# A change to a kernel

A Trainium2 kernel in Tile for eight cores. Each change is traced through the code before it is run; then its result is given, and at the end why.

## The inputs

From the reference program:

~~~python
D_MODEL = 1024
BATCH = 1
SEQ = 256
DEPTH = 2
CHUNK = 64
EPS = 1e-6
PLE_DIM = 256
D_FF = 2816
FFN_RES = 0.5
N_EVEN = (DEPTH + 1) // 2
N_ODD = DEPTH // 2
GLA_HEADS = 4
GLA_V = D_MODEL // 2
GLA_DV = GLA_V // GLA_HEADS
GLA_QK = GLA_V // 2
GLA_DK = GLA_QK // GLA_HEADS
GLA_RANK = 16
GLA_GATE_TEMP = 16.0
LRU_WIDTH = D_MODEL // 2
LRU_BLOCKS = 8
LRU_BW = LRU_WIDTH // LRU_BLOCKS
CONV_W = 4
LRU_C = 8.0
MIX0_SPLITS = [int(c) for c in np.cumsum([GLA_QK, GLA_QK, GLA_V, GLA_V, GLA_RANK, LRU_WIDTH])]
MIX0_COLS = 2 * GLA_QK + 2 * GLA_V + GLA_RANK + 2 * LRU_WIDTH
MIX0_OUT = GLA_V + LRU_WIDTH
HG_DK = 128
HG_HEADS = D_MODEL // HG_DK
HG_DV = 128
HG_K = HG_HEADS * HG_DK
HG_V = HG_HEADS * HG_DV
MIX1_SPLITS = [HG_K, 2 * HG_K, 2 * HG_K + HG_V]
MIX1_COLS = 2 * HG_K + 2 * HG_V
kernel_name = 'hybrid_gla_rglru_hgrn2_macaron_ple'
~~~

The reference program's inputs, by name, type and shape, before any split over the cores:

~~~text
x: bfloat16 [1, 256, 1024]
p: bfloat16 [2, 1, 256, 256]
ffn_norm: bfloat16 [2, 2, 1024]
ffn_w1: bfloat16 [2, 2, 1024, 2816]
ffn_w3: bfloat16 [2, 2, 1024, 2816]
ffn_w2: bfloat16 [2, 2, 2816, 1024]
mix_norm: bfloat16 [2, 1024]
ple_norm: bfloat16 [2, 1024]
ple_proj: bfloat16 [2, 256, 1024]
ple_gate: bfloat16 [2, 1024, 1024]
final_norm: bfloat16 [1024]
m0_w_in: bfloat16 [1, 1024, 2576]
gla_gate_up: bfloat16 [1, 16, 256]
gla_gate_bias: bfloat16 [1, 256]
gla_head_norm: bfloat16 [1, 128]
lru_conv_w: bfloat16 [1, 4, 512]
lru_conv_b: bfloat16 [1, 512]
lru_wa: bfloat16 [1, 8, 64, 64]
lru_ba: bfloat16 [1, 512]
lru_wx: bfloat16 [1, 8, 64, 64]
lru_bx: bfloat16 [1, 512]
lru_lambda: bfloat16 [1, 512]
m0_w_out: bfloat16 [1, 1024, 1024]
m1_w_in: bfloat16 [1, 1024, 4096]
hgrn_lb_logits: bfloat16 [2, 1024]
hgrn_head_norm: bfloat16 [1, 128]
m1_w_out: bfloat16 [1, 1024, 1024]
~~~

## The kernel

This version passes the check below. Lines that stand in the diff are not repeated here, as marked.

~~~python
from concourse import mybir
import concourse.bass as bass
BF = mybir.dt.bfloat16
F32 = mybir.dt.float32
I32 = mybir.dt.int32
AF = mybir.ActivationFunctionType
OP = mybir.AluOpType
ALL = ("core_a", "core_b", "hbm")
# ... lines 9 to 14 stand in the diff
        "ffn_norm": (None, None, ALL),
        "ffn_w1": (None, None, None, ALL),
        "ffn_w3": (None, None, None, ALL),
        "ffn_w2": (None, None, ALL, None),
        "mix_norm": (None, ALL),
        "ple_norm": (None, ALL),
        "ple_proj": (None, None, ALL),
        "ple_gate": (None, None, ALL),
        "final_norm": (ALL,),
        "gla_gate_up": (None, None, ("core_a", "core_b")),
        "gla_gate_bias": (None, ("core_a", "core_b")),
        "gla_head_norm": (None, "hbm"),
        "lru_conv_w": (None, None, ALL),
        "lru_conv_b": (None, ALL),
        "lru_wa": (None, ALL, None, None),
        "lru_ba": (None, ALL),
        "lru_wx": (None, ALL, None, None),
        "lru_bx": (None, ALL),
        "lru_lambda": (None, ALL),
        "hgrn_lb_logits": (None, ALL),
        "m1_w_out": (None, ALL, None),
    }
def kernel(tc, ins, outs):
    nc = tc.nc
    with (
        tc.sbuf_pool(name="wp", bufs=1) as wp,
        tc.sbuf_pool(name="sb", bufs=2) as sb,
        tc.psum_pool(name="pp", bufs=1) as pp,
    ):
        Kernel(tc, nc, ins, outs, wp, sb, pp).run()
class Kernel:
    def __init__(self, tc, nc, ins, outs, wp, sb, pp):
        self.tc, self.nc, self.ins, self.outs = tc, nc, ins, outs
        self.wp, self.sb, self.pp = wp, sb, pp
    def bank(self, tag, bufs):
        return self.pp.tile([128, 512], F32, tag=tag, bufs=bufs, name=tag)
    def u(self):
        return self.bank("u", 3)
    def o(self):
        return self.bank("o", 2)
    def consts(self):
        nc, wp = self.nc, self.wp
        self.idf = wp.tile([128, 128], F32, name="idf")
        nc.gpsimd.memset(self.idf[:], 0.0)
        nc.gpsimd.affine_select(out=self.idf[:], in_=self.idf[:], compare_op=OP.not_equal, fill=1.0,
                                base=0, pattern=[[-1, 128]], channel_multiplier=1)
        self.idb = wp.tile([128, 128], BF, name="idb")
        nc.vector.tensor_copy(self.idb[:], self.idf[:])
        self.idh = wp.tile([128, 128], BF, name="idh")
        nc.vector.tensor_scalar_mul(self.idh[:], self.idf[:], 0.5)
        self.ones_b = wp.tile([128, 8], BF, name="ones_b")
# ... lines 66 to 71 stand in the diff
        nc, wp = self.nc, self.wp
        self.xl = wp.tile([128, 2, 128], BF, name="xl")
        nc.sync.dma_start(out=self.xl[:], in_=self.ins["x"][0].rearrange("(h p) d -> p h d", p=128))
        vr = wp.tile([40, 128], BF, name="vr")
        nc.vector.memset(vr[:], 0.0)
        i = self.ins
        q = nc.scalar
        q.dma_start(out=vr[0:4, :], in_=i["ffn_norm"][:, :, :].rearrange("a b d -> (a b) d"))
        q.dma_start(out=vr[4:6, :], in_=i["mix_norm"][:, :])
        q.dma_start(out=vr[6:8, :], in_=i["ple_norm"][:, :])
        q.dma_start(out=vr[8:9, :], in_=i["final_norm"][:].unsqueeze(0))
        q.dma_start(out=vr[9:11, :], in_=i["hgrn_lb_logits"][:, :])
        q.dma_start(out=vr[11:12, :], in_=i["hgrn_head_norm"][:, :])
        q.dma_start(out=vr[12:13, 0:64], in_=i["gla_head_norm"][:, :])
        q.dma_start(out=vr[13:17, 64:128], in_=i["lru_conv_w"][0])
        q.dma_start(out=vr[17:18, 64:128], in_=i["lru_conv_b"][:, :])
        q.dma_start(out=vr[18:19, 64:128], in_=i["lru_ba"][:, :])
        q.dma_start(out=vr[19:20, 64:128], in_=i["lru_bx"][:, :])
        q.dma_start(out=vr[20:21, 64:128], in_=i["lru_lambda"][:, :])
        self.vr = vr
    def vecs(self):
        nc, wp = self.nc, self.wp
        ps = self.o()
        nc.tensor.matmul(ps[:, 0:40], self.vr[:, :], self.idb[0:40, 0:40], start=True, stop=True)
        self.vc = wp.tile([128, 40], F32, name="vc")
        nc.vector.tensor_copy(self.vc[:], ps[:, 0:40])
        self.cols = dict(
            ffn=lambda l, s: self.vc[:, 2 * l + s:2 * l + s + 1],
            mix=lambda l: self.vc[:, 4 + l:5 + l],
# ... lines 101 to 124 stand in the diff
        pT = self.wp.tile([128, 2, 256], BF, name=f"pT{l}")
        ps = self.o()
        for k in range(2):
            for h in range(2):
                nc.tensor.matmul(ps[:, k * 256 + h * 128:k * 256 + h * 128 + 128],
                                 pl[:, h, k * 128:(k + 1) * 128], self.idb[:], start=True, stop=True)
        nc.vector.tensor_copy(pT[:].rearrange("p a b -> p (a b)"), ps[:])
        ps2 = self.o()
        for k in range(2):
            nc.tensor.matmul(ps2[:, 0:256], wj[:, k], pT[:, k], start=k == 0, stop=k == 1)
        pp_ = self.wp.tile([128, 256], F32, name=f"pp{l}")
        nc.vector.tensor_scalar_mul(pp_[:], ps2[:, 0:256], 0.5)
        return pp_
    def load_m1(self):
        nc, wp, ins = self.nc, self.wp, self.ins
        pid = self.pid
# ... lines 141 to 152 stand in the diff
        pid = self.pid
        head = pid >> 1
        half = pid & 1
        w = ins["m0_w_in"][0].rearrange("(k p) f -> p k f", p=128)
# ... lines 157 to 181 stand in the diff
        lT = wp.tile([16, 8, 128], BF, name="lT")
        for a in range(2):
            ps = self.o()
            for k in range(4):
                nc.tensor.matmul(ps[0:16, k * 128:(k + 1) * 128], m["wl"][:, a * 4 + k], self.idb[:], start=True, stop=True)
            nc.vector.tensor_copy(lT[:, a * 4:a * 4 + 4].rearrange("p a b -> p (a b)"), ps[0:16, :])
        ps = self.o()
        for k in range(8):
            nc.tensor.matmul(ps[:, k * 64:(k + 1) * 64], lT[:, k], m["up"][:], start=True, stop=True)
        nc.vector.tensor_copy(m["wt"][:, :, 192:256], ps[:].rearrange("p (k f) -> p k f", k=8))
        sm = wp.tile([128, 128], F32, name="sm")
        nc.vector.memset(sm[:], 1.0)
        nc.gpsimd.affine_select(out=sm[:], in_=sm[:], compare_op=OP.is_gt, fill=0.0, base=0,
                                pattern=[[-1, 128]], channel_multiplier=1)
        ind = wp.tile([128, 2], BF, name="ind")
        nc.vector.memset(ind[:], 0.0)
        nc.vector.memset(ind[0:64, 0:1], 1.0)
        nc.vector.memset(ind[64:128, 1:2], 1.0)
        m["ind"] = ind
        nc.vector.memset(sm[64:128, 0:64], 0.0)
        smb = wp.tile([128, 128], BF, name="smb")
        nc.vector.tensor_copy(smb[:], sm[:])
        m["sm"] = smb
        R = slice(64, 128)
        vc = self.vc
        lw = wp.tile([128, 4, 3, 128], BF, name="lw")
        nc.vector.memset(lw[R], 0.0)
        for j in range(4):
            cw = vc[R, 13 + j:14 + j]
            nc.vector.tensor_scalar_mul(lw[R, j, 0, 64:128], m["wa"][R, 0], cw)
            nc.vector.tensor_scalar_mul(lw[R, j, 1, 64:128], m["wa"][R, 1], cw)
            nc.vector.tensor_scalar_mul(lw[R, j, 2, 64:128], self.idf[R, 64:128], cw)
        m["lw"] = lw
        wz = wp.tile([128, 2, 128], BF, name="wz")
        nc.vector.memset(wz[R], 0.0)
        nc.vector.tensor_copy(wz[R, :, 64:128], m["wa"][R])
        cbb = wp.tile([128, 1], BF, name="cbb")
        nc.vector.tensor_copy(cbb[R], vc[R, 17:18])
        ps = self.o()
        nc.tensor.matmul(ps[:, 0:1], wz[R, 0], cbb[R], start=True, stop=True)
        nc.tensor.matmul(ps[:, 1:2], wz[R, 1], cbb[R], start=True, stop=True)
        bz = wp.tile([128, 2], F32, name="bz")
        nc.vector.tensor_add(bz[R], ps[R, 0:2], vc[R, 18:20])
        m["bz"] = bz
        t = wp.tile([128, 4], F32, name="lamt")
        lam = vc[R, 20:21]
        nc.vector.scalar_tensor_tensor(t[R, 0:1], lam, -1.0, lam, OP.mult, OP.min)
        nc.scalar.activation(t[R, 1:2], t[R, 0:1], AF.Exp)
        nc.scalar.activation(t[R, 1:2], t[R, 1:2], AF.Ln, bias=1.0)
# ... lines 231 to 237 stand in the diff
        S = wp.tile([64, 128], F32, name="S0")
        nc.vector.memset(S[:], 0.0)
        m["S"] = S
        cb = wp.tile([128, 3 + 256], BF, name="cbuf")
        nc.vector.memset(cb[R, 0:3], 0.0)
        m["cbuf"] = cb
        m["h"] = wp.tile([128, 256], F32, name="hs")
        m["hc"] = 0.0
    def prep_m1(self):
        nc, wp = self.nc, self.wp
        t = wp.tile([128, 4], F32, name="lbt")
        nc.vector.tensor_sub(t[:, 0:1], self.vc[:, 10:11], self.vc[:, 9:10])
        nc.scalar.activation(t[:, 1:2], t[:, 0:1], AF.Tanh, scale=0.5)
        nc.vector.tensor_scalar(t[:, 2:3], t[:, 1:2], 0.25, 0.75, OP.mult, OP.add)
        nc.vector.tensor_scalar(t[:, 3:4], t[:, 1:2], -0.25, 0.25, OP.mult, OP.add)
# ... lines 253 to 258 stand in the diff
        pay = sb.tile([128, H], BF, tag=f"pay{h}", name="pay")
# ... lines 260 to 293 stand in the diff
        ps = self.stb[h][:, 384:512]
        nc.tensor.matmul(ps[:, 0:H], rcol[:].to_broadcast([128, 128]), self.idf[:], start=True, stop=True, skip_group_check=True)
# ... lines 296 to 356 stand in the diff
        ops = []
        for b in range(2):
            ps = self.o()
            for dt in range(4):
# ... lines 361 to 442 stand in the diff
            for j in range(4):
                nc.tensor.matmul(pg[:, n * H:(n + 1) * H], lw[HI, j, n], cb[HI, h * H + j:h * H + j + H],
                                 start=j == 0, stop=j == 3)
# ... lines 446 to 475 stand in the diff
            nc.tensor.matmul(psf[:, 0:H], wf[:, k, 0:128], xg[:, k], start=k == 0, stop=k == 7)
# ... lines 477 to 487 stand in the diff
        nc.vector.tensor_scalar(f[:], f[:], m["c2"], m["c1"], OP.mult, OP.add)
# ... lines 489 to 495 stand in the diff
        nc.vector.tensor_mul(kd[:].rearrange("p (c t) -> p c t", c=2), kk[:].rearrange("p (c t) -> p c t", c=2), D[:, :, 1:65])
        vs = T("vs", [128, 128], BF)
        nc.scalar.activation(vs[:], psv[:, 0:128], AF.Copy, scale=rcol[:])
        qg = T("qg", [128, 2, H], F32)
        nc.vector.tensor_mul(qg[:], psq[:, 0:2 * H].rearrange("p (a b) -> p a b", a=2),
                             rb[:].unsqueeze(1).to_broadcast([128, 2, H]))
        q = T("qb", [128, H], BF)
# ... lines 503 to 535 stand in the diff
        sq = sb.tile([128, H], BF, tag=f"sq{h}", name="sq")
# ... lines 537 to 602 stand in the diff
~~~

## The check

Each version is built for the chip and then run in the instruction-level simulator with its race detector on. The run must end, and the outputs must be finite and agree with the reference within bounds. A version can fail by a data race, a semaphore race, a deadlock, NaN or inf, wrong values, a read of memory that it has not written, or a refusal by the build. The simulator fills memory that was never written with NaN and refuses most reads of bytes that still belong to an earlier tile. Tile gives a tile its slot at its first write; tiles of one tag take their slots in the order in which the code first writes them, while other ready work may be reordered; a deadlock over slots is found when the kernel is built. The race detector takes semaphore waits and drains, with what follows from them, as order. Queue order serves between TensorE's matmuls and transposes, except in the row-tile case below; on another engine it does not order a compute instruction's write after an earlier compute instruction's read, whatever the distance. It also counts as data races, when nothing orders them, two engines on one PSUM bank and 32-partition quadrant, reads included; two matmuls from different row tiles of one tiling mode into one bank and quadrant; and two Pool instructions in which different Q7 cores both read or both write the same 16 partitions, the cores being counted from each operand's start partition. A wait on an engine's compute instruction covers its earlier compute instructions. Most reads of SBUF or PSUM bytes last written under another tensor's name are refused, padding included.

## Change 1, to the kernel above

~~~diff
--- before.py
+++ after.py
@@ -9,6 +9,7 @@
 G = [list(range(8))]
 EPS = 1e-6
 H = 128
+MM = 58
 def input_shard_spec():
     return {
         "x": (None, None, ALL),
@@ -66,6 +67,8 @@
         nc.vector.memset(self.ones_b[:], 1.0)
         self.ones_f = wp.tile([128, 8], F32, name="ones_f")
         nc.vector.memset(self.ones_f[:], 1.0)
+        self.nhalf = wp.tile([128, 1], F32, name="nhalf")
+        nc.vector.memset(self.nhalf[:], -0.5)
         self.zeros = wp.tile([128, 64], F32, name="zeros")
         nc.vector.memset(self.zeros[:], 0.0)
     def load_x(self):
@@ -101,24 +104,44 @@
             ple=lambda l: self.vc[:, 6 + l:7 + l],
             fin=self.vc[:, 8:9],
         )
+    def piece(self, us, out, in_):
+        self.pieces.append((self.group, us, out, in_))
+    def feed(self, us, dep=None):
+        while self.pieces and us > 0.25:
+            us -= self.issue(dep)
+    def require(self, group):
+        while any(p[0] == group for p in self.pieces):
+            self.issue(None)
+    def issue(self, dep):
+        _, cost, out, in_ = self.pieces.pop(0)
+        d = self.nc.sync.dma_start(out=out, in_=in_)
+        if dep is not None:
+            self.tc.add_manual_dep(d.ins, dep.ins.name,
+                                   mybir.DependencyInfo(mybir.DependencyClass.Sync, mybir.DependencyReason.DATA),
+                                   reason="pace weight loads")
+        return cost
     def load_ffn(self, l, s):
-        nc, wp, ins = self.nc, self.wp, self.ins
+        wp, ins = self.wp, self.ins
         w1 = wp.tile([128, 8, 352], BF, name=f"w1_{l}{s}")
         w3 = wp.tile([128, 8, 352], BF, name=f"w3_{l}{s}")
         w2 = wp.tile([128, 3, 1024], BF, name=f"w2_{l}{s}")
-        nc.sync.dma_start(out=w1[:], in_=ins["ffn_w1"][l, s].rearrange("(k p) f -> p k f", p=128))
-        nc.sync.dma_start(out=w3[:], in_=ins["ffn_w3"][l, s].rearrange("(k p) f -> p k f", p=128))
-        nc.sync.dma_start(out=w2[:, 0:2], in_=ins["ffn_w2"][l, s, 0:256].rearrange("(k p) f -> p k f", p=128))
-        nc.sync.dma_start(out=w2[0:96, 2], in_=ins["ffn_w2"][l, s, 256:352])
+        s1 = ins["ffn_w1"][l, s].rearrange("(k p) f -> p k f", p=128)
+        s3 = ins["ffn_w3"][l, s].rearrange("(k p) f -> p k f", p=128)
+        for k in (0, 4):
+            self.piece(1.09, w1[:, k:k + 4], s1[:, k:k + 4])
+            self.piece(1.09, w3[:, k:k + 4], s3[:, k:k + 4])
+        for k in range(2):
+            self.piece(0.79, w2[:, k], ins["ffn_w2"][l, s, k * 128:(k + 1) * 128])
+        self.piece(0.6, w2[0:96, 2], ins["ffn_w2"][l, s, 256:352])
         return w1, w3, w2
     def load_ple(self, l):
-        nc, wp, ins = self.nc, self.wp, self.ins
+        wp, ins = self.wp, self.ins
         wg = wp.tile([128, 8, 128], BF, name=f"wg{l}")
-        nc.sync.dma_start(out=wg[:], in_=ins["ple_gate"][l].rearrange("(k p) f -> p k f", p=128))
+        self.piece(1.46, wg[:], ins["ple_gate"][l].rearrange("(k p) f -> p k f", p=128))
         wj = wp.tile([128, 2, 128], BF, name=f"wj{l}")
-        nc.sync.dma_start(out=wj[:], in_=ins["ple_proj"][l].rearrange("(k p) f -> p k f", p=128))
+        self.piece(0.36, wj[:], ins["ple_proj"][l].rearrange("(k p) f -> p k f", p=128))
         pl = wp.tile([128, 2, 256], BF, name=f"pl{l}")
-        nc.sync.dma_start(out=pl[:], in_=ins["p"][l, 0].rearrange("(h p) d -> p h d", p=128))
+        self.piece(0.36, pl[:], ins["p"][l, 0].rearrange("(h p) d -> p h d", p=128))
         return wg, wj, pl
     def prep_ple(self, l, wj, pl):
         nc = self.nc
@@ -141,12 +164,12 @@
         w = ins["m1_w_in"][0].rearrange("(k p) f -> p k f", p=128)
         wt = wp.tile([128, 8, 256], BF, name="m1wt")
         wf = wp.tile([128, 8, 384], BF, name="m1wf")
-        nc.sync.dma_start(out=wt[:, :, 0:128], in_=w[:, :, bass.ds(pid * 128 + 2048, 128)])
-        nc.sync.dma_start(out=wf[:, :, 0:128], in_=w[:, :, bass.ds(pid * 128 + 1024, 128)])
-        nc.sync.dma_start(out=wf[:, :, 128:256], in_=w[:, :, bass.ds(pid * 128, 128)])
-        nc.sync.dma_start(out=wf[:, :, 256:384], in_=w[:, :, bass.ds(pid * 128 + 3072, 128)])
+        self.piece(1.46, wt[:, :, 0:128], w[:, :, bass.ds(pid * 128 + 2048, 128)])
+        self.piece(1.46, wf[:, :, 0:128], w[:, :, bass.ds(pid * 128 + 1024, 128)])
+        self.piece(1.46, wf[:, :, 128:256], w[:, :, bass.ds(pid * 128, 128)])
+        self.piece(1.46, wf[:, :, 256:384], w[:, :, bass.ds(pid * 128 + 3072, 128)])
         wo = wp.tile([128, 1024], BF, name="m1wo")
-        nc.sync.dma_start(out=wo[:], in_=ins["m1_w_out"][0])
+        self.piece(1.46, wo[:], ins["m1_w_out"][0])
         return wt, wf, wo
     def load_m0(self):
         nc, wp, ins = self.nc, self.wp, self.ins
@@ -157,25 +180,24 @@
         wt = wp.tile([128, 8, 256], BF, name="m0wt")
         wf = wp.tile([128, 8, 256], BF, name="m0wf")
         wl = wp.tile([128, 8, 16], BF, name="m0wl")
-        d = nc.sync.dma_start
-        d(out=wl[:], in_=w[:, :, 1536:1552])
-        d(out=wt[:, :, 0:64], in_=w[:, :, bass.ds(pid * 64 + 512, 64)])
-        d(out=wt[:, :, 64:128], in_=w[:, :, bass.ds(head * 128 + (1 - half) * 64 + 512, 64)])
-        d(out=wt[:, :, 128:192], in_=w[:, :, bass.ds(head * 64 + 256, 64)])
-        d(out=wf[:, :, 0:64], in_=w[:, :, bass.ds(pid * 64 + 1024, 64)])
-        d(out=wf[:, :, 64:128], in_=w[:, :, bass.ds(pid * 64 + 2064, 64)])
-        d(out=wf[:, :, 128:192], in_=w[:, :, bass.ds(head * 64, 64)])
-        d(out=wf[:, :, 192:256], in_=w[:, :, bass.ds(pid * 64 + 1552, 64)])
+        self.piece(0.73, wl[:], w[:, :, 1536:1552])
+        self.piece(0.73, wt[:, :, 0:64], w[:, :, bass.ds(pid * 64 + 512, 64)])
+        self.piece(0.73, wt[:, :, 64:128], w[:, :, bass.ds(head * 128 + (1 - half) * 64 + 512, 64)])
+        self.piece(0.73, wt[:, :, 128:192], w[:, :, bass.ds(head * 64 + 256, 64)])
+        self.piece(0.73, wf[:, :, 0:64], w[:, :, bass.ds(pid * 64 + 1024, 64)])
+        self.piece(0.73, wf[:, :, 64:128], w[:, :, bass.ds(pid * 64 + 2064, 64)])
+        self.piece(0.73, wf[:, :, 128:192], w[:, :, bass.ds(head * 64, 64)])
+        self.piece(0.73, wf[:, :, 192:256], w[:, :, bass.ds(pid * 64 + 1552, 64)])
         wo = wp.tile([128, 1024], BF, name="m0wo")
-        d(out=wo[0:64], in_=ins["m0_w_out"][0, bass.ds(pid * 64, 64)])
-        d(out=wo[64:128], in_=ins["m0_w_out"][0, bass.ds(pid * 64 + 512, 64)])
+        self.piece(0.4, wo[0:64], ins["m0_w_out"][0, bass.ds(pid * 64, 64)])
+        self.piece(0.4, wo[64:128], ins["m0_w_out"][0, bass.ds(pid * 64 + 512, 64)])
         up = wp.tile([16, 64], BF, name="m0up")
-        d(out=up[:], in_=ins["gla_gate_up"][0])
+        self.piece(0.02, up[:], ins["gla_gate_up"][0])
         bb = wp.tile([128, 64], BF, name="m0bb")
-        d(out=bb[:], in_=ins["gla_gate_bias"][0].partition_broadcast(128))
+        self.piece(0.05, bb[:], ins["gla_gate_bias"][0].partition_broadcast(128))
         wa = wp.tile([128, 2, 64], BF, name="lruw")
-        d(out=wa[64:128, 0], in_=ins["lru_wa"][0, 0])
-        d(out=wa[64:128, 1], in_=ins["lru_wx"][0, 0])
+        self.piece(0.05, wa[64:128, 0], ins["lru_wa"][0, 0])
+        self.piece(0.05, wa[64:128, 1], ins["lru_wx"][0, 0])
         return dict(wt=wt, wf=wf, wl=wl, wo=wo, up=up, bb=bb, wa=wa)
     def prep_m0(self, m):
         nc, wp = self.nc, self.wp
@@ -231,7 +253,10 @@
         nc.vector.tensor_scalar(t[R, 2:3], lam, 0.0, None, OP.min)
         nc.vector.tensor_sub(t[R, 2:3], t[R, 2:3], t[R, 1:2])
         nc.vector.tensor_scalar_mul(t[R, 3:4], t[R, 2:3], 8.0)
+        l16 = wp.tile([128, 1], F32, name="l16")
+        nc.vector.tensor_scalar_mul(l16[R], t[R, 2:3], 16.0)
         m["l8"] = t[R, 3:4]
+        m["l16"] = l16[R]
         hn = wp.tile([128, 1], F32, name="hn8")
         nc.vector.tensor_scalar_mul(hn[:], vc[:, 12:13], 0.125)
         m["hn8"] = hn
@@ -253,6 +278,12 @@
         S = wp.tile([128, 128], F32, name="S1")
         nc.vector.memset(S[:], 0.0)
         return dict(c1=t[:, 2:3], c2=t[:, 3:4], S=S)
+    def stats_send(self, h, sq):
+        nc, sb = self.nc, self.sb
+        stp = self.stb[h][:, 128:256]
+        nc.tensor.matmul(stp[0:1, 0:H], self.ones_b[:, 0:1], sq[:], start=True, stop=True, skip_group_check=True)
+        sts = sb.tile([1, H], F32, tag=f"sts{h}", name="sts")
+        return sts, nc.vector.tensor_copy(sts[:], stp[0:1, 0:H])
     def post(self, h, gcol):
         nc, sb, tc = self.nc, self.sb, self.tc
         xr = self.xres[h]
@@ -260,34 +291,30 @@
         nc.vector.tensor_scalar_mul(pay[:], xr[:, 0:H], gcol)
         sq = sb.tile([128, H], BF, tag=f"sq{h}", name="sq")
         nc.scalar.activation(sq[:], xr[:, 0:H], AF.Square)
-        stp = self.stb[h][:, 128:256]
-        nc.tensor.matmul(stp[0:1, 0:H], self.ones_b[:, 0:1], sq[:], start=True, stop=True, skip_group_check=True)
-        sts = sb.tile([1, H], F32, tag=f"sts{h}", name="sts")
-        nc.vector.tensor_copy(sts[:], stp[0:1, 0:H])
         xg = sb.tile([128, 8, H], BF, tag=f"xg{h}", name="xg")
         ssr = sb.tile([8, H], F32, tag=f"ssr{h}", name="ssr")
-        with tc.collective(replica_groups=G, shared_outs=[xg[:], ssr[:]], sems=2, stream=f"s{h}") as cc:
+        with tc.collective(replica_groups=G, shared_outs=[xg[:]], sems=1, stream=f"g{h}") as cc:
             inc = cc.remote_dma_broadcast_einops(xg[:], pay[:], remote_sem=cc.sems[0], repeat="R p f -> S p R f")
-            inc2 = cc.remote_dma_broadcast_einops(ssr[:], sts[:], remote_sem=cc.sems[1], repeat="R p f -> S (R p) f")
             cc.wait_inc(cc.sems[0], inc, acquire=[xg[:]])
-            cc.wait_inc(cc.sems[1], inc2, acquire=[ssr[:]])
-        rcol = self.rstd_col(h, ssr[:], self.ones_f[0:8, 0:1], 1.0 / 1024)
-        return xg, rcol, self.bcast(h, rcol)
+        yield 8 * MM, 450
+        sts, cp = self.stats_send(h, sq)
+        with tc.collective(replica_groups=G, shared_outs=[ssr[:]], sems=1, stream=f"t{h}") as cc:
+            inc = cc.remote_dma_broadcast_einops(ssr[:], sts[:], remote_sem=cc.sems[0], repeat="R p f -> S (R p) f")
+            cc.wait_inc(cc.sems[0], inc, acquire=[ssr[:]])
+        self.feed(0.7, cp)
+        self.act[h] = (xg, ssr)
+        yield MM, 1800
+    def rstd(self, h, ssr):
+        return self.rstd_col(h, ssr[:], self.ones_f[0:8, 0:1], 1.0 / 1024)
     def rstd_col(self, h, lhsT, rhs, scale, tag=""):
         nc, sb = self.nc, self.sb
         ps = self.stb[h][:, 256:257]
         h = f"{tag}{h}"
         nc.tensor.matmul(ps[:, 0:1], lhsT, rhs, start=True, stop=True, skip_group_check=True)
-        w = sb.tile([128, 4], F32, tag=f"ms{h}", name="ms")
-        hv, t, y = w[:, 0:1], w[:, 1:2], w[:, 2:3]
+        ms = sb.tile([128, 1], F32, tag=f"ms{h}", name="ms")
+        nc.vector.tensor_scalar(ms[:], ps, scale, EPS, OP.mult, OP.add)
         rcol = sb.tile([128, 1], F32, tag=f"rc{h}", name="rc")
-        nc.vector.tensor_scalar(hv, ps[:, 0:1], scale * 0.5, EPS * 0.5, OP.mult, OP.add)
-        nc.vector.tensor_scalar(t.bitcast(I32), hv.bitcast(I32), 1, None, OP.logical_shift_right)
-        nc.vector.tensor_scalar(y.bitcast(I32), t.bitcast(I32), -1, 0x5F3759DF - 0x400000, OP.mult, OP.add)
-        for dst in (y, rcol[:]):
-            nc.vector.tensor_mul(t, y, y)
-            nc.vector.tensor_mul(t, t, hv)
-            nc.vector.scalar_tensor_tensor(dst, t, 1.5, y, OP.subtract, OP.mult)
+        nc.gpsimd.tensor_tensor(rcol[:], ms[:], self.nhalf[:], op=OP.pow)
         return rcol
     def bcast(self, h, rcol, tag="rb"):
         nc, sb = self.nc, self.sb
@@ -296,61 +323,83 @@
         rb = sb.tile([128, H], F32, tag=f"{tag}{h}", name="rb")
         nc.vector.tensor_copy(rb[:], ps[:, 0:H])
         return rb
-    def scatter_reduce(self, h, ops, idm):
+    def scatter_reduce(self, h, ops, idm, pe):
         nc, sb, tc = self.nc, self.sb, self.tc
         snd = sb.tile([128, 8, H], BF, tag=f"snd{h}", name="snd")
-        for b in range(2):
-            dst = snd[:, 4 * b:4 * b + 4].rearrange("p a b -> p (a b)")
-            if b == 0:
-                nc.vector.tensor_copy(dst, ops[b][:])
-            else:
-                nc.scalar.copy(dst, ops[b][:])
+        flat = snd[:].rearrange("p a b -> p (a b)")
+        nc.vector.tensor_copy(flat[:, 0:512], ops[0][:])
+        cp = nc.scalar.copy(flat[:, 512:1024], ops[1][:])
         rcv = sb.tile([128, 8, H], BF, tag=f"rcv{h}", name="rcv")
-        with tc.collective(replica_groups=G, shared_outs=[rcv[:]], sems=1, stream=f"s{h}") as cc:
+        with tc.collective(replica_groups=G, shared_outs=[rcv[:]], sems=1, stream=f"a{h}") as cc:
             inc = cc.remote_dma_broadcast_einops(rcv[:], snd[:], remote_sem=cc.sems[0], rearrange="R p S f -> S p R f")
             cc.wait_inc(cc.sems[0], inc, acquire=[rcv[:]])
+        self.feed(1.6, cp)
+        yield pe, 2700
         for r in range(8):
             nc.tensor.matmul(self.xres[h][:, 0:H], idm[:], rcv[:, r], start=False, stop=r == 7, skip_group_check=True)
-    def ffn(self, h, act, w):
+    def ffn(self, h, w):
         nc, sb = self.nc, self.sb
         w1, w3, w2 = w
-        xg, rcol, rb = act
+        xg, ssr = self.act[h]
         a = sb.tile([128, 3, H], BF, tag=f"a{h}", name="a")
-        for m in range(3):
+        pss = []
+        def up(m):
             M = 128 if m < 2 else 96
             ps = self.u()
             for i, wt in enumerate((w1, w3)):
                 for k in range(8):
                     nc.tensor.matmul(ps[0:M, i * H:(i + 1) * H], wt[:, k, m * 128:m * 128 + M], xg[:, k],
                                      start=k == 0, stop=k == 7)
+            pss.append(ps)
+        def act(m, rb):
+            M = 128 if m < 2 else 96
+            ps = pss[m]
             t = sb.tile([128, 2, H], BF, tag=f"t{h}", name="t")
             nc.vector.tensor_mul(t[0:M], ps[0:M, 0:2 * H].rearrange("p (a b) -> p a b", a=2),
                                  rb[0:M].unsqueeze(1).to_broadcast([M, 2, H]))
             s = sb.tile([128, H], BF, tag=f"s{h}", name="s")
             nc.scalar.activation(s[0:M], t[0:M, 0], AF.Silu)
             nc.vector.tensor_mul(a[0:M, m], s[0:M], t[0:M, 1])
-        ops = []
-        for b in range(2):
-            ps = self.o()
-            for dt in range(4):
-                for m in range(3):
-                    M = 128 if m < 2 else 96
+        def down(b, ms):
+            for m in ms:
+                M = 128 if m < 2 else 96
+                for dt in range(4):
                     c = (4 * b + dt) * 128
-                    nc.tensor.matmul(ps[:, dt * H:(dt + 1) * H], w2[0:M, m, c:c + 128], a[0:M, m],
-                                     start=m == 0, stop=m == 2)
-            ops.append(ps)
-        self.scatter_reduce(h, ops, self.idh)
-    def ple(self, h, act, wg, pp_):
+                    nc.tensor.matmul(ops[b][:, dt * H:(dt + 1) * H], w2[0:M, m, c:c + 128], a[0:M, m],
+                                     start=m == 0 and dt == 0, stop=m == 2, skip_group_check=True)
+        up(0)
+        rcol = self.rstd(h, ssr)
+        yield 16 * MM, 0
+        up(1)
+        rb = self.bcast(h, rcol)
+        act(0, rb)
+        act(1, rb)
+        yield 16 * MM, 0
+        up(2)
+        act(2, rb)
+        yield 16 * MM, 150
+        ops = [self.o(), self.o()]
+        down(0, (0, 1))
+        down(1, (0, 1))
+        down(0, (2,))
+        down(1, (2,))
+        yield from self.scatter_reduce(h, ops, self.idh, 24 * MM)
+    def ple(self, h, wg, pp_):
         nc, sb = self.nc, self.sb
-        xg, rcol, rb = act
+        xg, ssr = self.act[h]
         ps = self.u()
         for k in range(8):
             nc.tensor.matmul(ps[:, 0:H], wg[:, k], xg[:, k], start=k == 0, stop=k == 7)
+        yield 8 * MM, 300
+        rcol = self.rstd(h, ssr)
+        yield 10, 900
+        rb = self.bcast(h, rcol)
         t = sb.tile([128, H], F32, tag=f"pt{h}", name="pt")
         nc.vector.tensor_mul(t[:], ps[:, 0:H], rb[:])
         nc.scalar.activation(t[:], t[:], AF.Tanh, scale=0.5)
         up = sb.tile([128, H], BF, tag=f"pu{h}", name="pu")
         nc.vector.scalar_tensor_tensor(up[:], t[:], 1.0, pp_[:, h * H:(h + 1) * H], OP.add, OP.mult)
+        yield 260, 1400
         nc.tensor.matmul(self.xres[h][:, 0:H], self.idb[:], up[:], start=False, stop=True, skip_group_check=True)
     def w_out(self, h, wo, og):
         nc = self.nc
@@ -361,82 +410,51 @@
                 c = (4 * b + dt) * 128
                 nc.tensor.matmul(ps[:, dt * H:(dt + 1) * H], wo[:, c:c + 128], og[:], start=True, stop=True)
             ops.append(ps)
-        self.scatter_reduce(h, ops, self.idb)
-    def mix0(self, h, act, m):
+        yield from self.scatter_reduce(h, ops, self.idb, 8 * MM)
+    def mix0(self, h, m):
         nc, sb = self.nc, self.sb
-        xg, rcol, rb = act
+        xg, ssr = self.act[h]
         LO, HI = slice(0, 64), slice(64, 128)
-        psT = self.u()
-        for k in range(8):
-            nc.tensor.matmul(psT[:, 0:256], xg[:, k], m["wt"][:, k], start=k == 0, stop=k == 7)
+        T = lambda name, shape, dt: sb.tile(shape, dt, tag=f"{name}{h}", name=name, bufs=1)
         psF = self.u()
         for i in range(2):
             for k in range(8):
                 nc.tensor.matmul(psF[:, i * H:(i + 1) * H], m["wf"][:, k, i * 128:(i + 1) * 128], xg[:, k],
                                  start=k == 0, stop=k == 7)
-        T = lambda name, shape, dt: sb.tile(shape, dt, tag=f"{name}{h}", name=name, bufs=1)
+        rcol = self.rstd(h, ssr)
+        yield 16 * MM, 0
+        psT = self.u()
+        for k in range(8):
+            nc.tensor.matmul(psT[:, 0:256], xg[:, k], m["wt"][:, k], start=k == 0, stop=k == 7)
+        rb = self.bcast(h, rcol)
         z = T("z", [128, 64], F32)
         nc.vector.scalar_tensor_tensor(z[:], psT[:, 192:256], rcol[:], m["bb"][:], OP.mult, OP.add)
         za = T("za", [128, 64], F32)
         nc.vector.scalar_tensor_tensor(za[:], z[:], -1.0, z[:], OP.mult, OP.min)
         nc.scalar.activation(za[:], za[:], AF.Exp)
         nc.scalar.activation(za[:], za[:], AF.Ln, bias=1.0)
+        vk = T("vk", [128, 192], BF)
+        nc.scalar.activation(vk[:], psT[:, 0:192], AF.Copy, scale=rcol[:])
         nc.vector.tensor_scalar(z[:], z[:], -1.0, 0.0, OP.mult, OP.max)
         lf = T("lf", [128, 64], BF)
         nc.vector.tensor_add(lf[:], z[:], za[:])
-        ps = self.u()
-        nc.tensor.matmul(ps[:, 0:64], m["sm"][:], lf[:], start=True, stop=True)
-        nc.tensor.matmul(ps[0:64, 64:66], lf[:], m["ind"][:], start=True, stop=True)
+        gx = T("gx", [128, 2, H], F32)
+        nc.vector.tensor_mul(gx[:, 1], psF[:, H:2 * H], rb[:])
+        cb = m["cbuf"]
+        nc.gpsimd.tensor_copy(cb[HI, 3 + h * H:3 + (h + 1) * H], gx[HI, 1])
+        nc.vector.tensor_mul(gx[:, 0], psF[:, 0:H], rb[:])
+        q = T("q", [64, H], BF)
+        nc.gpsimd.tensor_copy(q[:], gx[LO, 1])
+        yield 16 * MM + 260, 1000
+        st = self.stb[h]
+        nc.tensor.matmul(st[:, 0:64], m["sm"][:], lf[:], start=True, stop=True, skip_group_check=True)
+        nc.tensor.matmul(st[0:64, 64:66], lf[:], m["ind"][:], start=True, stop=True, skip_group_check=True)
         D = T("D", [128, 64], F32)
-        nc.scalar.activation(D[:], ps[:, 0:64], AF.Exp, scale=-1.0 / 16)
+        nc.scalar.activation(D[:], st[:, 0:64], AF.Exp, scale=-1.0 / 16)
         g2 = T("g2", [64, 2], F32)
-        nc.scalar.activation(g2[:], ps[0:64, 64:66], AF.Exp, scale=-1.0 / 16)
+        nc.scalar.activation(g2[:], st[0:64, 64:66], AF.Exp, scale=-1.0 / 16)
         kd = T("kd", [128, 64], BF)
-        nc.vector.scalar_tensor_tensor(kd[:], psT[:, 128:192], rcol[:], D[:], OP.mult, OP.mult)
-        vs = T("vs", [128, 128], BF)
-        nc.scalar.activation(vs[:], psT[:, 0:128], AF.Copy, scale=rcol[:])
-        gx = T("gx", [128, 2, H], F32)
-        nc.vector.tensor_mul(gx[:], psF[:, 0:2 * H].rearrange("p (a b) -> p a b", a=2),
-                             rb[:].unsqueeze(1).to_broadcast([128, 2, H]))
-        q = T("q", [64, H], BF)
-        nc.vector.tensor_copy(q[:], gx[LO, 1])
-        cb = m["cbuf"]
-        nc.vector.tensor_copy(cb[HI, 3 + h * H:3 + (h + 1) * H], gx[HI, 1])
-        kv = []
-        for c in range(2):
-            R = slice(64 * c, 64 * c + 64)
-            pk = self.u()
-            nc.tensor.matmul(pk[0:64, 0:128], kd[R], vs[R], start=True, stop=True)
-            kv.append(pk)
-        po = self.u()
-        for c in range(2):
-            S = T(f"S{c}", [64, 128], F32)
-            nc.vector.scalar_tensor_tensor(S[:], m["S"][:], g2[:, c:c + 1], kv[c][0:64, 0:128], OP.mult, OP.add)
-            m["S"] = S
-            Sb = T(f"Sb{c}", [64, 128], BF)
-            nc.vector.tensor_copy(Sb[:], S[:])
-            nc.tensor.matmul(po[:, 64 * c:64 * c + 64], Sb[:], q[:, 64 * c:64 * c + 64], start=True, stop=True)
-        osq = T("osq", [128, H], BF)
-        nc.scalar.activation(osq[:], po[:, 0:H], AF.Square)
-        og = T("og", [64, H], F32)
-        nc.vector.tensor_scalar_mul(og[:], po[LO, 0:H], m["hn8"][LO])
-        rco = self.rstd_col(h, osq[:], self.ones_b[:, 0:1], 1.0 / (64 * 128), "o")
-        rbo = self.bcast(h, rco, "rbo")
-        zz = T("zz", [128, H], F32)
-        nc.vector.tensor_scalar(zz[LO], gx[LO, 0], -43.0, None, OP.max)
-        t = T("gt", [128, H], F32)
-        nc.vector.tensor_mul(t[HI], gx[HI, 0], gx[HI, 0])
-        nc.vector.tensor_scalar(t[HI], t[HI], 0.044715 * 1.5957691216057308, 1.5957691216057308, OP.mult, OP.add)
-        nc.vector.tensor_mul(t[HI], t[HI], gx[HI, 0])
-        nc.vector.tensor_scalar(zz[HI], t[HI], -43.0, None, OP.max)
-        nc.scalar.activation(zz[:], zz[:], AF.Exp, scale=-1.0)
-        nc.scalar.activation(zz[:], zz[:], AF.Ln, bias=1.0)
-        nc.scalar.activation(zz[:], zz[:], AF.Exp, scale=-1.0)
-        sg = T("sg", [128, H], F32)
-        nc.vector.tensor_mul(sg[:], zz[:], gx[:, 0])
-        oy = T("oy", [128, H], BF)
-        nc.vector.tensor_mul(og[:], og[:], sg[LO])
-        nc.vector.tensor_mul(oy[LO], og[:], rbo[LO])
+        nc.vector.tensor_mul(kd[:], vk[:, 128:192], D[:])
         lw = m["lw"]
         pg = self.u()
         for n in range(3):
@@ -446,30 +464,76 @@
         e = T("e", [128, 2, H], F32)
         for n in range(2):
             nc.vector.tensor_scalar(e[HI, n], pg[HI, n * H:(n + 1) * H], m["bz"][HI, n:n + 1], -43.0, OP.add, OP.max)
+        xc = T("xc", [128, H], F32)
+        nc.vector.tensor_scalar(xc[HI], pg[HI, 2 * H:3 * H], self.vc[HI, 17:18], None, OP.add)
         nc.scalar.activation(e[HI], e[HI], AF.Exp, scale=-1.0)
         nc.scalar.activation(e[HI], e[HI], AF.Ln, bias=1.0)
         r = T("r", [128, H], F32)
         nc.scalar.activation(r[HI], e[HI, 0], AF.Exp, scale=-1.0)
+        m2 = T("m2", [128, H], F32)
+        nc.scalar.activation(m2[HI], r[HI], AF.Exp, scale=m["l16"])
         av = T("av", [128, H], F32)
         nc.scalar.activation(av[HI], r[HI], AF.Exp, scale=m["l8"])
-        m2 = T("m2", [128, H], F32)
-        nc.vector.tensor_mul(m2[HI], av[HI], av[HI])
-        nc.vector.tensor_scalar(m2[HI], m2[HI], -1.0, 1.0, OP.mult, OP.add)
-        nc.vector.tensor_scalar(m2[HI], m2[HI], 1e-18, None, OP.max)
-        nc.scalar.activation(m2[HI], m2[HI], AF.Ln)
+        nc.vector.tensor_scalar(m2[HI], m2[HI], 1.0 - 2.0 ** -24, None, OP.min)
+        nc.scalar.activation(m2[HI], m2[HI], AF.Ln, scale=-1.0, bias=1.0)
         nc.vector.scalar_tensor_tensor(m2[HI], m2[HI], 0.5, e[HI, 1], OP.mult, OP.subtract)
         nc.scalar.activation(m2[HI], m2[HI], AF.Exp)
         uu = T("uu", [128, H], F32)
-        nc.vector.scalar_tensor_tensor(uu[HI], pg[HI, 2 * H:3 * H], self.vc[HI, 17:18], m2[HI], OP.add, OP.mult)
+        nc.vector.tensor_mul(uu[HI], xc[HI], m2[HI])
         hs = m["h"]
         nc.vector.tensor_tensor_scan(hs[HI, h * H:(h + 1) * H], av[HI], uu[HI], m["hc"], OP.mult, OP.add)
         m["hc"] = hs[HI, (h + 1) * H - 1:(h + 1) * H]
+        yield 14 * MM, 500
+        kv = []
+        for c in range(2):
+            R = slice(64 * c, 64 * c + 64)
+            pk = self.u()
+            nc.tensor.matmul(pk[0:64, 0:128], kd[R], vk[R, 0:128], start=True, stop=True)
+            kv.append(pk)
+        Sp = m["S"]
+        Sbs = []
+        for c in range(2):
+            Sb = T(f"Sb{c}", [64, 128], BF)
+            nc.vector.scalar_tensor_tensor(Sb[:], Sp[:], g2[:, c:c + 1], kv[c][0:64, 0:128], OP.mult, OP.add)
+            S = T(f"S{c}", [64, 128], F32)
+            nc.vector.scalar_tensor_tensor(S[:], Sp[:], g2[:, c:c + 1], kv[c][0:64, 0:128], OP.mult, OP.add)
+            Sp = S
+            Sbs.append(Sb)
+        m["S"] = Sp
+        yield 2 * MM, 500
+        po = self.u()
+        nc.tensor.matmul(po[:, 0:64], Sbs[0][:], q[:, 0:64], start=True, stop=True)
+        yield MM, 400
+        nc.tensor.matmul(po[:, 64:128], Sbs[1][:], q[:, 64:128], start=True, stop=True)
+        osq = T("osq", [128, H], BF)
+        nc.scalar.activation(osq[:], po[:, 0:H], AF.Square)
+        zz = T("zz", [128, H], F32)
+        nc.vector.tensor_scalar(zz[LO], gx[LO, 0], -43.0, None, OP.max)
+        t = T("gt", [128, H], F32)
+        nc.gpsimd.tensor_mul(t[HI], gx[HI, 0], gx[HI, 0])
+        nc.gpsimd.tensor_scalar(t[HI], t[HI], 0.044715 * 1.5957691216057308, 1.5957691216057308, OP.mult, OP.add)
+        nc.gpsimd.tensor_mul(t[HI], t[HI], gx[HI, 0])
+        nc.vector.tensor_scalar(zz[HI], t[HI], -43.0, None, OP.max)
+        nc.scalar.activation(zz[:], zz[:], AF.Exp, scale=-1.0)
+        nc.scalar.activation(zz[:], zz[:], AF.Ln, bias=1.0)
+        nc.scalar.activation(zz[:], zz[:], AF.Exp, scale=-1.0)
+        sg = T("sg", [128, H], F32)
+        nc.vector.tensor_mul(sg[:], zz[:], gx[:, 0])
+        og = T("og", [64, H], F32)
+        nc.vector.scalar_tensor_tensor(og[:], po[LO, 0:H], m["hn8"][LO], sg[LO], OP.mult, OP.mult)
+        oy = T("oy", [128, H], BF)
         nc.vector.tensor_mul(oy[HI], hs[HI, h * H:(h + 1) * H], sg[HI])
-        self.w_out(h, m["wo"], oy)
-    def mix1(self, h, act, w, m):
+        yield MM, 350
+        rco = self.rstd_col(h, osq[:], self.ones_b[:, 0:1], 1.0 / (64 * 128), "o")
+        yield 10, 950
+        rbo = self.bcast(h, rco, "rbo")
+        nc.vector.tensor_mul(oy[LO], og[:], rbo[LO])
+        yield 260, 700
+        yield from self.w_out(h, m["wo"], oy)
+    def mix1(self, h, w, m):
         nc, sb = self.nc, self.sb
         wt, wf, wo = w
-        xg, rcol, rb = act
+        xg, ssr = self.act[h]
         T = lambda name, shape, dt: sb.tile(shape, dt, tag=f"{name}{h}", name=name, bufs=1)
         psf = self.u()
         for k in range(8):
@@ -477,11 +541,14 @@
         psv = self.u()
         for k in range(8):
             nc.tensor.matmul(psv[:, 0:128], xg[:, k], wt[:, k, 0:128], start=k == 0, stop=k == 7)
+        rcol = self.rstd(h, ssr)
+        yield 16 * MM, 0
         psq = self.u()
         for i in range(2):
             for k in range(8):
                 nc.tensor.matmul(psq[:, i * H:(i + 1) * H], wf[:, k, 128 + i * 128:256 + i * 128], xg[:, k],
                                  start=k == 0, stop=k == 7)
+        rb = self.bcast(h, rcol)
         f = T("f", [128, H], F32)
         nc.vector.tensor_mul(f[:], psf[:, 0:H], rb[:])
         nc.scalar.activation(f[:], f[:], AF.Tanh, scale=0.5)
@@ -489,7 +556,7 @@
         kk = T("kk", [128, H], F32)
         nc.gpsimd.tensor_scalar(kk[:], f[:], -1.0, 1.0, OP.mult, OP.add)
         D = T("Dp", [128, 2, 65], F32)
-        nc.vector.memset(D[:, :, 64:65], 1.0)
+        nc.gpsimd.memset(D[:, :, 64:65], 1.0)
         kd = T("kdT", [128, H], BF)
         for c in range(2):
             nc.vector.tensor_tensor_scan(D[:, c, 63::-1], f[:, 64 * c:64 * c + 64][:, ::-1], self.zeros[:], 1.0, OP.mult, OP.add)
@@ -503,33 +570,45 @@
         nc.scalar.activation(q[:], qg[:, 0], AF.Silu)
         sg = T("sg", [128, H], F32)
         nc.scalar.activation(sg[:], qg[:, 1], AF.Silu)
+        yield 16 * MM + 260, 2400
         pkt = self.u()
         nc.tensor.matmul(pkt[:, 0:128], kd[:], self.idb[:], start=True, stop=True)
         kt = T("kt", [128, 128], BF)
-        nc.scalar.copy(kt[:], pkt[:, 0:128])
+        nc.vector.tensor_copy(kt[:], pkt[:, 0:128])
+        yield MM, 400
         kv = []
         for c in range(2):
             R = slice(64 * c, 64 * c + 64)
             pk = self.u()
             nc.tensor.matmul(pk[:, 0:128], kt[R], vs[R], start=True, stop=True)
             kv.append(pk)
+        Sp = m["S"]
+        Sbs = []
+        for c in range(2):
+            Sb = T(f"Tb{c}", [128, 128], BF)
+            nc.vector.scalar_tensor_tensor(Sb[:], Sp[:], D[:, c, 0:1], kv[c][:, 0:128], OP.mult, OP.add)
+            S = T(f"T{c}", [128, 128], F32)
+            nc.vector.scalar_tensor_tensor(S[:], Sp[:], D[:, c, 0:1], kv[c][:, 0:128], OP.mult, OP.add)
+            Sp = S
+            Sbs.append(Sb)
+        m["S"] = Sp
+        yield 2 * MM, 500
         po = self.u()
-        for c in range(2):
-            S = T(f"S{c}", [128, 128], F32)
-            nc.vector.scalar_tensor_tensor(S[:], m["S"][:], D[:, c, 0:1], kv[c][:, 0:128], OP.mult, OP.add)
-            m["S"] = S
-            Sb = T(f"Sb{c}", [128, 128], BF)
-            nc.vector.tensor_copy(Sb[:], S[:])
-            nc.tensor.matmul(po[:, 64 * c:64 * c + 64], Sb[:], q[:, 64 * c:64 * c + 64], start=True, stop=True)
+        nc.tensor.matmul(po[:, 0:64], Sbs[0][:], q[:, 0:64], start=True, stop=True)
+        yield MM, 400
+        nc.tensor.matmul(po[:, 64:128], Sbs[1][:], q[:, 64:128], start=True, stop=True)
         osq = T("osq", [128, H], BF)
         nc.scalar.activation(osq[:], po[:, 0:H], AF.Square)
         og = T("og1", [128, H], F32)
         nc.vector.scalar_tensor_tensor(og[:], po[:, 0:H], self.vc[:, 11:12], sg[:], OP.mult, OP.mult)
+        yield MM, 350
         rco = self.rstd_col(h, osq[:], self.ones_b[:, 0:1], 1.0 / 128, "o")
+        yield 10, 950
         rbo = self.bcast(h, rco, "rbo")
         oy = T("oy", [128, H], BF)
         nc.vector.tensor_mul(oy[:], og[:], rbo[:])
-        self.w_out(h, wo, oy)
+        yield 260, 700
+        yield from self.w_out(h, wo, oy)
     def final(self, h):
         nc, sb, tc = self.nc, self.sb, self.tc
         xr = self.xres[h]
@@ -537,66 +616,100 @@
         nc.scalar.activation(sq[:], xr[:, 0:H], AF.Square)
         xs = sb.tile([128, H], BF, tag=f"xs{h}", name="xs")
         nc.vector.tensor_scalar_mul(xs[:], xr[:, 0:H], self.cols["fin"])
-        stp = self.stb[h][:, 128:256]
-        nc.tensor.matmul(stp[0:1, 0:H], self.ones_b[:, 0:1], sq[:], start=True, stop=True, skip_group_check=True)
-        sts = sb.tile([1, H], F32, tag=f"sts{h}", name="sts")
-        nc.vector.tensor_copy(sts[:], stp[0:1, 0:H])
+        yield MM, 450
+        sts, cp = self.stats_send(h, sq)
         ps = self.u()
         nc.tensor.matmul(ps[:, 0:128], xs[:], self.idb[:], start=True, stop=True)
         pay = sb.tile([128, 128], BF, tag=f"pay{h}", name="pay")
         nc.scalar.copy(pay[:], ps[:, 0:128])
         xg = sb.tile([128, 8, 128], BF, tag=f"xg{h}", name="xg")
         ssr = sb.tile([8, H], F32, tag=f"ssr{h}", name="ssr")
-        with tc.collective(replica_groups=G, shared_outs=[xg[:], ssr[:]], sems=2, stream=f"s{h}") as cc:
+        with tc.collective(replica_groups=G, shared_outs=[xg[:], ssr[:]], sems=2, stream=f"g{h}") as cc:
             inc2 = cc.remote_dma_broadcast_einops(ssr[:], sts[:], remote_sem=cc.sems[1], repeat="R p f -> S (R p) f")
             inc = cc.remote_dma_broadcast_einops(xg[:], pay[:], remote_sem=cc.sems[0], repeat="R p f -> S p R f")
             cc.wait_inc(cc.sems[1], inc2, acquire=[ssr[:]])
             cc.wait_inc(cc.sems[0], inc, acquire=[xg[:]])
-        rcol = self.rstd_col(h, ssr[:], self.ones_f[0:8, 0:1], 1.0 / 1024)
+        yield 2 * MM, 1800
+        rcol = self.rstd(h, ssr)
         ob = sb.tile([128, 1024], BF, tag=f"ob{h}", name="ob")
         nc.vector.tensor_scalar_mul(ob[:], xg[:].rearrange("p a b -> p (a b)"), rcol[:])
         nc.sync.dma_start(out=self.outs[0][0, h * H:(h + 1) * H], in_=ob[:])
+        yield 10, 0
+    def flow(self, h):
+        c = self.cols
+        nc = self.nc
+        yield from self.post(h, c["ffn"](0, 0))
+        yield from self.ffn(h, self.w00)
+        yield from self.post(h, c["mix"](0))
+        yield from self.mix0(h, self.m0)
+        yield from self.post(h, c["ffn"](0, 1))
+        self.require("w01")
+        yield from self.ffn(h, self.w01)
+        yield from self.post(h, c["ple"](0))
+        if h == 0:
+            self.require("p0")
+            self.pp0 = self.prep_ple(0, self.p0[1], self.p0[2])
+        yield from self.ple(h, self.p0[0], self.pp0)
+        yield from self.post(h, c["ffn"](1, 0))
+        self.require("w10")
+        yield from self.ffn(h, self.w10)
+        yield from self.post(h, c["mix"](1))
+        self.require("w1m")
+        yield from self.mix1(h, self.w1m, self.m1)
+        yield from self.post(h, c["ffn"](1, 1))
+        self.require("w11")
+        yield from self.ffn(h, self.w11)
+        yield from self.post(h, c["ple"](1))
+        if h == 0:
+            self.require("p1")
+            self.pp1 = self.prep_ple(1, self.p1[1], self.p1[2])
+        yield from self.ple(h, self.p1[0], self.pp1)
+        yield from self.final(h)
     def run(self):
-        nc = self.nc
+        nc, tc = self.nc, self.tc
         self.pid = nc.sync.partition_id()
+        self.pieces = []
+        self.act = [None, None]
         self.load_x()
-        w00 = self.load_ffn(0, 0)
-        m0 = self.load_m0()
-        w01 = self.load_ffn(0, 1)
-        p0 = self.load_ple(0)
-        w10 = self.load_ffn(1, 0)
-        w1m = self.load_m1()
-        w11 = self.load_ffn(1, 1)
-        p1 = self.load_ple(1)
+        self.group = "w00"
+        self.w00 = self.load_ffn(0, 0)
+        self.group = "m0"
+        self.m0 = self.load_m0()
+        self.group = "w01"
+        self.w01 = self.load_ffn(0, 1)
+        self.group = "p0"
+        self.p0 = self.load_ple(0)
+        self.group = "w10"
+        self.w10 = self.load_ffn(1, 0)
+        self.group = "w1m"
+        self.w1m = self.load_m1()
+        self.group = "w11"
+        self.w11 = self.load_ffn(1, 1)
+        self.group = "p1"
+        self.p1 = self.load_ple(1)
         self.consts()
+        nc.scalar.preload_act_table_set("silu_and_others")
         self.vecs()
-        nc.scalar.preload_act_table_set("silu_and_others")
         HH = range(2)
         res = self.bank("res", 1)
         self.xres = [res[:, h * H:(h + 1) * H] for h in HH]
         self.stb = [self.bank(f"st{h}", 1) for h in HH]
         for h in HH:
             nc.tensor.matmul(self.xres[h], self.xl[:, h], self.idb[:], start=h == 0, stop=True, skip_group_check=True)
-        c = self.cols
-        act = [self.post(h, c["ffn"](0, 0)) for h in HH]
-        m1 = self.prep_m1()
-        def stage(fn, nxt):
-            for h in HH:
-                fn(h)
-                if nxt is not None:
-                    act[h] = self.post(h, nxt)
-        stage(lambda h: self.ffn(h, act[h], w00), c["mix"](0))
-        nc.scalar.preload_act_table_set("natural_log_exp_and_others")
-        self.prep_m0(m0)
-        stage(lambda h: self.mix0(h, act[h], m0), c["ffn"](0, 1))
-        nc.scalar.preload_act_table_set("silu_and_others")
-        stage(lambda h: self.ffn(h, act[h], w01), c["ple"](0))
-        pp0 = self.prep_ple(0, p0[1], p0[2])
-        stage(lambda h: self.ple(h, act[h], p0[0], pp0), c["ffn"](1, 0))
-        stage(lambda h: self.ffn(h, act[h], w10), c["mix"](1))
-        stage(lambda h: self.mix1(h, act[h], w1m, m1), c["ffn"](1, 1))
-        stage(lambda h: self.ffn(h, act[h], w11), c["ple"](1))
-        pp1 = self.prep_ple(1, p1[1], p1[2])
-        stage(lambda h: self.ple(h, act[h], p1[0], pp1), None)
-        for h in HH:
-            self.final(h)
+        self.m1 = self.prep_m1()
+        self.require("m0")
+        self.prep_m0(self.m0)
+        with tc.manual_schedule(engines={mybir.EngineType.PE, mybir.EngineType.SP}):
+            flows = [self.flow(h) for h in HH]
+            ready = [0.0, 0.0]
+            pe = 0.0
+            live = [True, True]
+            while any(live):
+                h = min((i for i in HH if live[i]), key=lambda i: (ready[i], i))
+                try:
+                    dur, lat = next(flows[h])
+                except StopIteration:
+                    live[h] = False
+                    continue
+                pe = max(pe, ready[h]) + dur
+                ready[h] = pe + lat
~~~

### Trace

1. The diff in order.
- `MM = 58`: cost constant. `nhalf`: new [128,1] F32 in `wp`, memset to -0.5.
- `piece/feed/require/issue`: weight loads queue in a list and go out on `nc.sync` later, some with a manual Sync dependency.
- `load_ffn`, `load_ple`, `load_m1`, `load_m0`: DMAs become pieces; w1, w3 and w2 are split finer.
- `l16`: new [128,1].
- `post`: two collectives, streams `g{h}` and `t{h}`; `stats_send` uses bank `st{h}` columns 128:256.
- `rstd_col`: Newton steps replaced by a Pool `pow`.
- `scatter_reduce`: stream `a{h}`. `ffn.down`: loop order and start flags.
- `mix0`, `mix1`: generators; `psum` columns `st[:,0:66]`; new tiles `vk`, `xc`, `T0/T1/Tb0/Tb1`; several ops moved to Pool.
- `final`, `flow`, `run`: two generators interleaved under `manual_schedule` for PE and SP.

2. Is every weight issued before its first reader? `issue` pops index 0, and `require(group)` loops while any piece of that group remains. Groups are queued w00, m0, w01, p0, w10, w1m, w11, p1. `require("m0")` in `run` therefore drains all of w00 (7 pieces: four halves, three of w2) and m0. Later groups are each required before `ffn`, `prep_ple` or `mix1`. For w1, k=0 covers blocks 0:4 and k=4 covers 4:8; w2 covers 0, 1 and rows 0:96 of 2, and `down` reads `w2[0:M, 2]` with M=96. `p0` is required only for `h == 0`, so flow 1 relies on flow 0 being earlier, which step 3 examines.

3. Can flow 1 overtake flow 0 in the code order? That would spoil `pp0`, `m["S"]`, `m["hc"]` and the conv halo in `cbuf`. Both flows yield the same (dur, lat) sequence. At first ready=[0,0] and the tie goes to i=0. Suppose flow 0 did yield n first: `pe` only grows, so ready[1] after n is not below ready[0] after n, and a tie again selects 0. Hence flow 0 takes n+1 first, up to the end. State passes 0 to 1: `cb[HI, 128:131]`, which h=1's conv starts with, was written by h=0's copy into columns 3:131. Columns 0:3 have the memset.

4. Three `u` banks with PE in fixed order: can a slot wait for a later matmul? In `ffn`, `up(0)` is held until `bcast`, which follows `up(1)`: one held, one more needed. `mix0`: `psF` held, `psT` needed. `ple`: one held, nothing more needed. `mix1` holds `psf` and `psv`; `psq` precedes `bcast`. Worst case is flow 1 holding one: psf, psv and that one fill three slots. `psv` is read only by `vs`, which needs `rcol` from `rstd` in the first segment; ACT is not in manual order, so `vs` runs and frees it. If both flows are in mix1, `psv` of each frees the same way, leaving psf0 and psf1 plus one slot. `po` is held alone, and the `pk` pair needs only `g2` or `D` and an earlier S. No cycle appears. Banks total 3+2+1+2 = 8. The `o` pair is copied out at once by DVE and ACT.

5. SP in fixed order: each manual dependency names `cp`, created before the DMA in the code, so every edge points backward provided the first argument is the waiter; `reason="pace weight loads"` and the argument form (instruction, name) fit that reading. The collectives are entered in the same order on all cores, with one stream per role and side.

6. `down` start flags: `start=m == 0 and dt == 0`. The first matmul clears the bits of the 2 KiB bank over all four quadrants; dt=1..3 at m=0 find clear bits and overwrite; m=1 and m=2 add. The Trainium skill's PSUM page gives exactly this idiom for groups with disjoint columns. Interleaving banks 0 and 1 disturbs nothing, as each bank has one clear.

7. Bank `st{h}`: columns 0:66, 128:256, 256, 384:512. Each matmul is a complete single group with start, and a clear leaves data intact. `po[:,64:128]` with start likewise leaves columns 0:64. Engines on one bank belong to one tensor, which Tile serialises. The two `pk` matmuls come from row tiles 0 and 64 but go to different banks.

8. Values. `pow(ps*scale+EPS, -0.5)` is the former reciprocal root. `l16` is twice `l8` since `t[R,3]` is 8 times `t[R,2]`; exp(16·t·r) is a squared. The cap 1-2^-24 makes Ln's argument at least 2^-24, so no -inf. `vk` rounds k to bf16 once more before `kd`, a small loss. `Sb` gets the same expression as `S`; c=1 uses the updated `Sp`. `og` now multiplies by `sg` in one op.

9. Pool operands: `nhalf`, `ms`, `gx`, `cb`, `q`, `t`, `D` all lie in SBUF. `q` takes partitions 0:64 from `gx[LO,1]`, and `cb[HI]` takes 64:128 from 64:128. Do different Q7 cores touch the same data? The three ops on `t[HI]` all start at 64, so a partition meets the same core. `gx[HI]` reads also all start at 64. The full-height `pow` starts at 0 and would give partitions 64:79 to core 4, but its bytes are `ms`, `nhalf` and `rcol`, none shared with the HI ops. Within one flow, `cb` also follows `pow` through `bcast`, `rb` and `gx`. Between flows a HI op and a `pow` may be unordered; if the detector judged partitions alone without bytes, that would count. Residual doubt remains here, and over `pow` as a Pool tensor op, on which the Trainium skill does not say.

10. Tags and first writes: `S0`+h against `T0`+h and `Tb0`+h stay apart, so mix1's [128,128] state no longer shares with mix0's [64,128]. `D[:, :, 64:65]` is memset by Pool and 0..63 come from the reversed scans, before `kd` reads 1:65. `xc`, `m2` and `uu` are written on HI before HI reads. `zz` is filled on LO and HI before the full Exp. `ms` as [128,1] is wholly written. Space growth is a few KiB.

11. The u-slot order and the state order both close, weights are all issued, and PSUM flags are sound. The riskiest new access is the Pool work on `t[HI]` and `cb[HI]` beside full-height `pow`; it closes because the bytes are disjoint. The forecast is a pass, with a data race as the main alternative.

Verdict before the run: it passes the check (chance of passing: 73 in 100).

### Result

The version passed the check.

## Why change 1 passed

A near version deadlocked:

~~~text
concourse.bass_interp.DeadlockException: Deadlock detected!
Tile o_486 (needed by I-488, InstMatmult from kernel.py::363) is waiting for a slot of tag 'o' (without tag= or offset=, a tile's tag is its name) of pool 'pp' (bufs=2); all of that tag's slots are held by o_468, o_469.
If the tiles on a line above must be live at the same time, raise bufs= for their tag or give some of them another tag.
Core 0, ins I-489, InstMatmult from kernel.py::363 deadlocked waiting for instruction I-488, InstMatmult from kernel.py::363 to start in instruction I-489
[cut]
~~~

From that version to this one (the hunks that bear on the fault; 4 others are left out):

~~~diff
--- before.py
+++ after.py
@@ -373,12 +378,11 @@
         up(2)
         act(2, rb)
-        yield 16 * MM, 0
+        yield 16 * MM, 150
         ops = [self.o(), self.o()]
         down(0, (0, 1))
         down(1, (0, 1))
-        yield 16 * MM, 150
         down(0, (2,))
         down(1, (2,))
-        yield from self.scatter_reduce(h, ops, self.idh, 8 * MM)
+        yield from self.scatter_reduce(h, ops, self.idh, 24 * MM)
     def ple(self, h, wg, pp_):
         nc, sb = self.nc, self.sb
~~~

The place most easily broken is the `o` tag: two slots, while `tc.manual_schedule` fixes PE order over both flows.

In this version `ops = [self.o(), self.o()]`, all four `down` calls and both copies in `scatter_reduce` run with no `yield` between them. `w_out` also allocates and copies its pair without a yield, and `prep_ple` uses its banks inside one segment. So no PE instruction of the other flow falls between the first matmul into an `o` bank and the last one that its release needs.

The near version had `yield 16 * MM, 150` after `down(1, (0, 1))`. There one flow keeps both banks with two of their three `m` steps accumulated while the other flow's matmuls enter the PE order. The message fits: `o_486` waits, and "all of that tag's slots are held by o_468, o_469". The copies that free those banks need `down(0, (2,))` and `down(1, (2,))`, queued behind I-488. The message names no flow, but line 363 lies ten lines above the hunk's first line, `up(2)` at 373, which is the matmul in `down` if the lines between are as in this version. Within one flow the code places the matmuls and copies that release a pair before that flow's next request, so I-488 is the other flow's first `down` matmul.

The deciding rule, from the message and the code: a slot's release must not depend on PE work placed after the matmul that waits for that slot. Dropping the yield between the `down` calls, with its 150 given to the yield that already stood before the allocation, satisfies it.

On a chip. No chip run of this version is shown, and a pass in the simulator leaves that open.

The trace in hindsight. The forecast was right. Step 4 decided it, but only in part: it worked through the `u` tag and gave the real risk one sentence, "The `o` pair is copied out at once by DVE and ACT", without testing whether a `yield` falls between allocation and copies.



Step 9 left open, and step 11 took as settled, that disjoint bytes clear the detector, although the check speaks of partitions; that was a guess. The pass settles that neither those Pool accesses nor `pow` was refused, not which reason cleared them. Step 5 guessed the argument order of `add_manual_dep`; the pass shows no deadlock from it.

To carry over. When kernels become interleaved generators under a fixed PE order, check for every PSUM tag which tiles stay live across each `yield`, and whether their release needs PE work that comes after the other flow's request for the same tag.
